# A change to a kernel

A Trainium2 kernel in raw Bass. Each change is traced through the code before it is run; then its result is given, and at the end why.

## The inputs

From the reference program:

~~~python
D_MODEL = 1024
BATCH = 1
SEQ = 256
DEPTH = 1
GLA_HEADS = 4
GLA_DK = D_MODEL // 16
GLA_DV = D_MODEL // 8
GLA_LOWRANK = 16
GLA_TAU = 16.0
GLA_CHUNK = 64
MOBA_HEADS = 4
MOBA_DH = 128
MOBA_BLOCK = 256
MOBA_TOPK = 3
MOBA_QCHUNK = 32
NUM_BUCKETS = 32
MAX_DISTANCE = 128
MAX_EXACT = NUM_BUCKETS // 2
D_FF = 2816
FFN_RES = 0.5
EPS = 1e-6
N_MOD = 9
GLA_QK_W = GLA_HEADS * GLA_DK
GLA_V_W = GLA_HEADS * GLA_DV
MOBA_W = MOBA_HEADS * MOBA_DH
IN_SIZES = (GLA_QK_W, GLA_QK_W, GLA_V_W, GLA_LOWRANK, GLA_V_W, MOBA_W, MOBA_W, MOBA_W, D_MODEL, D_MODEL)
IN_WIDTH = sum(IN_SIZES)
GDN_HEADS = 4
GDN_HEAD_DIM = 128
MLSTM_HEADS = 4
MLSTM_HEAD_DIM = 128
GDN_W = GDN_HEADS * GDN_HEAD_DIM
MLSTM_W = MLSTM_HEADS * MLSTM_HEAD_DIM
CONV_WIDTH = 4
GDN_CHUNK = 64
MLSTM_CHUNK = 64
PROJ_SIZES = (3 * GDN_W, GDN_W, GDN_HEADS, GDN_HEADS,
              2 * MLSTM_W, MLSTM_W, MLSTM_W, MLSTM_HEADS, MLSTM_HEADS)
PROJ_DIM = sum(PROJ_SIZES)
MEM_TOKENS = 256
XA_HEADS = 4
def setup_inputs(seed=0):
    out = dict(first_inputs(seed))
    for name, value in second_inputs(seed + 1).items():
        if name != "x":
            out[name + "_2"] = value
    return out
def setup_inputs(seed=0):
    import zlib
    import numpy as np
    out = dict(_drawn_inputs(seed))
    spreads = {}
    factors = {'b_ada': 4.973,
     'norm_ff1': 5.728,
     'norm_mix': 3.671,
     'b_gla_lr': 7.547,
     'gla_norm': 7.993,
     'rel_bias': 2.795,
     'norm_ff2': 5.901,
     'norm_mix_w_2': 6.364,
     'gdn_norm_w_2': 64.886,
     'mlstm_i_bias_2': 64.0,
     'mlstm_norm_w_2': 200.0,
     'norm_xa_w_2': 37.061,
     'norm_mem_w_2': 31.955,
     'norm_ffn_w_2': 200.0,
     'norm_final_w_2': 183.164}
    for name, (base, spread) in spreads.items():
        noise = np.random.default_rng([zlib.crc32(name.encode()), seed]).standard_normal(out[name].shape)
        drawn = base * np.exp(spread * noise) if base else spread * noise
        out[name] = __import__('jax').numpy.asarray(drawn.astype(out[name].dtype))
    for name, factor in factors.items():
        out[name] = (out[name] * factor).astype(out[name].dtype)
    return out
~~~

## The kernel

This version passes the check below. Parts that the changes do not touch are left out, as marked.

~~~python
import math
from contextlib import ExitStack
import numpy as np
import concourse.bass as bass
from concourse import mybir
F32 = mybir.dt.float32
F32R = mybir.dt.float32r
U32 = mybir.dt.uint32
ALU = mybir.AluOpType
ACT = mybir.ActivationFunctionType
AX = mybir.AxisListType.X
EPS = 1e-6
NEG = -1e30
SLOT = 1024
# ... lines 15 to 21 stand in the diff
class Queue:
    def __init__(self, eng, sem):
        self.eng, self.sem, self.n, self.seen = eng, sem, 0, {}
    def __call__(self, *tokens):
        need = {}
        stack = list(tokens)
        while stack:
# ... lines 29 to 34 left out
            sem, key, val = t
            if need.get(key, (None, 0))[1] < val:
                need[key] = (sem, val)
        for key, (sem, val) in need.items():
            if self.seen.get(key, 0) < val:
                self.eng.wait_ge(sem, val)
                self.seen[key] = val
        return self.eng
    def mark(self, ins):
        ins.then_inc(self.sem, 1)
        self.n += 1
        return (self.sem, id(self.sem), self.n)
    @property
    def last(self):
        return (self.sem, id(self.sem), self.n) if self.n else None
class DmaSem:
    def __init__(self, sem):
        self.sem, self.n = sem, 0
    def mark(self, ins):
        ins.then_inc(self.sem, 16)
        self.n += 16
        return (self.sem, id(self.sem), self.n)
# ... lines 57 to 60 left out
    def alloc(self, name, n):
        n = (n + 7) // 8 * 8
        assert name not in self.used, name
        self.free_list.sort(key=lambda x: x[0])
        for i in range(len(self.free_list)):
            a0, end, toks, j = self.free_list[i][0], self.free_list[i][0], [], i
            while j < len(self.free_list) and self.free_list[j][0] == end and end - a0 < n:
                end = self.free_list[j][1]
                toks = toks + self.free_list[j][2]
                j += 1
            if end - a0 >= n:
                last = self.free_list[j - 1]
                del self.free_list[i:j]
                if end > a0 + n:
                    self.free_list.append((a0 + n, end, last[2]))
                self.used[name] = (a0, a0 + n)
                return self.t[:, a0:a0 + n], toks
        raise MemoryError(f"{name} {n}: {sorted(self.free_list, key=lambda x: x[0])} {self.used}")
    def free(self, name, *toks):
        a, b = self.used.pop(name)
        self.free_list.append((a, b, [t for t in toks if t is not None]))
# ... lines 82 to 84 left out
    def take(self, n=1):
        for i in range(len(self.avail)):
            b = self.avail[i]
            run = [b + k for k in range(n)]
            if all(x in self.avail for x in run):
                for x in run:
                    self.avail.remove(x)
                return b, [self.tok.get(x) for x in run]
        raise MemoryError("banks")
    def ap(self, b, n=1):
        return self.ps[:, b * 512:(b + n) * 512]
    def give(self, b, n, *toks):
        for x in range(b, b + n):
            self.tok[x] = list(toks)
            self.avail.append(x)
def bc(ap, shape):
    return ap.broadcast_to(shape)
def build(nc, D, out, tap=None):
# ... lines 103 to 105 left out
def program(nc, D, out, ctx, tap):
    def sb(name, shape, dt=F32):
        return ctx.enter_context(nc.sbuf_tensor(name, shape, dt))
    def sem(name):
        return ctx.enter_context(nc.semaphore(name))
# ... lines 111 to 113 left out
    uhi = sb("uhi", [128, 2048], F32R)
    ulo = sb("ulo", [128, 2048], F32R)
    mhi = sb("mhi", [128, 2048], F32R)
    mlo = sb("mlo", [128, 2048], F32R)
    Ft = sb("Ft", [128, FSIZE])
    ps = ctx.enter_context(nc.psum_tensor("ps", [128, 4096], F32))
    V = Queue(nc.vector, sem("s_v"))
    A = Queue(nc.scalar, sem("s_a"))
    T = Queue(nc.tensor, sem("s_t"))
    P = Queue(nc.gpsimd, sem("s_p"))
    S = Queue(nc.sync, sem("s_s"))
    F = Arena(Ft, FSIZE)
    PB = Banks(ps)
    def load(name, dst, src, q=A, *toks):
        s = DmaSem(sem("d_" + name))
        return s.mark(q(*toks).dma_start(dst, src))
    cst, _ = F.alloc("cst", C_SIZE)
    t_cst = load("cst", cst[:, 0:C_SIZE], D["consts"])
    ident = cst[:, C_ID:C_ID + 128]
# ... lines 133 to 135 left out
    vec, _ = F.alloc("vec", 56)
    vecs = vec.rearrange("p (v k) -> p v k", v=7)
    t_vec = load("vec", vec, D["vecs"])
    cc, _ = F.alloc("cc", 8)
    t_cc = load("cc", cc, D["c"])
    bcol, _ = F.alloc("bcol", 72)
    t_bcol = load("bcol", bcol, D["b_ada_col"])
    bcol9 = bcol.rearrange("p (c k) -> p c k", c=9)
    ones, _ = F.alloc("ones", 128)
    t_ones = V.mark(V().memset(ones, 1.0))
    onescol = ones[:, 0:1]
    mhalf, _ = F.alloc("mhalf", 16)
    t_mhalf = P.mark(P().memset(mhalf, -0.5))
    stream = []
# ... lines 150 to 180 left out
    raw_sem = [DmaSem(sem(f"raw{i}")) for i in range(NRAW)]
    raw_free = [None] * NRAW
    loaded, prepped, freed_raw = {}, {}, set()
    spl_free = [None] * NSPL
    state = dict(load=0, prep=0, use=0, spl=0)
# ... lines 186 to 189 left out
    cact, _ = F.alloc("cact", 8)
    t_cact = A.mark(A(t_cc).activation(cact, cc, ACT.Silu))
    def pump_loads():
        while state["load"] < len(stream) and (
# ... lines 194 to 196 left out
            loaded[j] = raw_sem[s].mark(
# ... lines 198 to 203 left out
    def prep(j):
        kind = stream[j][0]
        src = raw[:, (j % NRAW) * SLOT:(j % NRAW + 1) * SLOT]
        if kind == "w":
            p = state["spl"] % NSPL
            state["spl"] += 1
            hi, lo = whi[:, p * SLOT:(p + 1) * SLOT], wlo[:, p * SLOT:(p + 1) * SLOT]
            t1 = A.mark(A(loaded[j], spl_free[p]).activation(hi, src, ACT.Copy))
            t2 = V.mark(V(loaded[j], spl_free[p], t1).tensor_tensor(lo, src, hi.bitcast(F32),
                                                                    ALU.subtract))
            spl_of[j] = (p, hi, lo, [t1, t2])
            free_raw(j, t2)
        elif kind == "ada":
            c, k = stream[j][2:]
            acc = accs[c % 2]
            if k == 0:
                assert c < 2 or c - 2 in ada_done
                t = V.mark(V(loaded[j], t_cact, acc_free[c % 2]).tensor_scalar(
                    acc, src, cact[:, 0:1], None, ALU.mult))
            else:
                t = V.mark(V(loaded[j], ada_tok[c][0]).scalar_tensor_tensor(
                    acc, src, cact[:, k:k + 1], acc, ALU.mult, ALU.add))
            ada_tok[c] = (t, k)
# ... lines 227 to 239 stand in the diff
            k = state["prep"]
            if k not in loaded:
                break
            prep(k)
            state["prep"] += 1
        assert j in spl_of, j
        return (j,) + spl_of[j]
# ... lines 247 to 250 left out
    def release(slot, tok):
        j, p = slot[0], slot[1]
        if p is None:
            free_raw(j, tok)
        else:
            spl_free[p] = tok
    pump_loads()
    modc, _ = F.alloc("modc", 72)
    modc9 = modc.rearrange("p (c k) -> p c k", c=9)
    gain, _ = F.alloc("gain", 24)
# ... lines 261 to 263 left out
        acc, ready = accs[c % 2], ada_tok[c][0]
# ... lines 265 to 305 left out
        st, junk, w, wj, toks = squares[name]
        toks[i] = A.mark(A(tok, w, wj, *toks.values()).activation(junk, src, ACT.Square, accum_out=st[:, i:i + 1]))
        return toks[i]
    def rms(src, name, src_tok):
# ... lines 310 to 313 left out
        st, junk, _, _, toks = squares.pop(name)
        F.free("junk_" + name, *toks.values())
        t = V.mark(V(*toks.values()).tensor_tensor(st[:, 4:6], st[:, 0:4:2], st[:, 1:4:2], ALU.add))
        t = V.mark(V(t).tensor_scalar(st[:, 4:6], st[:, 4:6], 1.0 / 1024, EPS, ALU.mult, ALU.add))
        t = P.mark(P(t, t_mhalf).tensor_tensor(st[:, 6:8], st[:, 4:6], mhalf[:, 0:2], ALU.pow))
        return st[:, 6:8], t
    def split_into(hi, lo, src, *toks):
# ... lines 321 to 332 stand in the diff
        for q in range(4):
            b, w = PB.take()
# ... lines 335 to 344 left out
            for k in (kk, kk + 1):
                d, oo = u[:, (k - kk) * 256:(k - kk + 1) * 256], o[:, (k - kk) * 256:(k - kk + 1) * 256]
                g1, s1 = gcol[:, k:k + 1], None if scol is None else scol[:, k:k + 1]
                if q % 2:
                    tv = V.mark(V(t, ctok, reads[1]).tensor_scalar(
                        d, oo, g1, s1, ALU.mult, ALU.bypass if s1 is None else ALU.add))
                elif s1 is None:
                    tv = A.mark(A(t, ctok, reads[0]).activation(d, oo, ACT.Copy, scale=g1))
                else:
                    tv = A.mark(A(t, ctok, reads[0]).activation(d, oo, ACT.Identity, scale=g1, bias=s1))
            ta = tv
            PB.give(b, 1, ta, tv)
            ts = split_into(hi[:, q * 512:(q + 1) * 512], lo[:, q * 512:(q + 1) * 512], u, ta, tv, war)
            reads[q % 2] = ts
# ... lines 359 to 366 stand in the diff
        for k in range(nk):
            a, b = w_hi[:, k * 128:(k + 1) * 128], w_lo[:, k * 128:(k + 1) * 128]
            x, y = x_hi[:, k * 256:(k + 1) * 256], x_lo[:, k * 256:(k + 1) * 256]
            T(wtok, ready[k], war).matmul(o, a, x, start=(k == 0), stop=False)
            T().matmul(o, a, y, start=False, stop=False)
            m = T().matmul(o, b, x, start=False, stop=(k == nk - 1))
        return T.mark(m)
    def row_part(o, w_hi, w_lo, x_hi, x_lo, r, ks, ready, wtok, nk, war=None):
        for i, k in enumerate(ks):
            a, b = w_hi[:, i * 512:(i + 1) * 512], w_lo[:, i * 512:(i + 1) * 512]
            x = x_hi[:, k * 256 + r * 128:k * 256 + r * 128 + 128]
            y = x_lo[:, k * 256 + r * 128:k * 256 + r * 128 + 128]
            T(wtok, ready[k], war).matmul(o, x, a, start=(k == 0), stop=False)
# ... lines 380 to 387 stand in the diff
            release(s, t)
            PB.give(b, 1, evac(i, PB.ap(b)[:, 0:256], t))
            if after:
                after()
    def proj_row(x_hi, x_lo, ready, evac, n, after=None):
# ... lines 393 to 407 left out
        def f(o, t):
            return A.mark(A(t, war).activation(dst, o, ACT.Copy, scale=scale))
        return f
    h_, _ = F.alloc("h", 2048)
    h = h_.rearrange("p (r n) -> p r n", r=2)
    t_h = load("x", h, D["x"].rearrange("(r p) n -> p r n", p=128))
    h_tok = [t_h]
    def residual(g, gtok, norm):
        toks = []
        def f(i, r, o, t):
            hv = h[:, r, i * 512:(i + 1) * 512]
            if g is None:
                t = V.mark(V(t, h_tok[0]).tensor_tensor(hv, o, hv, ALU.add))
# ... lines 421 to 430 stand in the diff
        return f, toks
    def row_bc(name, n, src):
        ap, w = F.alloc(name, n)
        return ap, load(name, ap[:, 0:n], bc(src, [128, n]), P, w)
# ... lines 435 to 441 left out
            t = col_tile(PB.ap(b)[:, 0:256], sl[2], sl[3], mhi, mlo, mem_kv["ready"], sl[4], war=w)
# ... lines 443 to 467 left out
    def ffn(which, name, after):
        nonlocal m_free
        g = which
        c0 = 3 * which
        while which == 0 and len(ada_done) < 2:
            advance()
            ada_poll()
# ... lines 475 to 480 stand in the diff
            accb.append(b)
            accw.append(w)
        sg = [F.alloc(f"sg{i}", 256) for i in range(2)]
# ... lines 484 to 490 stand in the diff
            for r in range(2):
                for n in range(2):
                    o = PB.ap(accb[2 * n + r])
                    x = mhi[:, p * 256 + r * 128:p * 256 + r * 128 + 128]
                    y = mlo[:, p * 256 + r * 128:p * 256 + r * 128 + 128]
                    a, bb = s[2][:, n * 512:(n + 1) * 512], s[3][:, n * 512:(n + 1) * 512]
# ... lines 497 to 517 stand in the diff
            pfree[f % 2] = hid[f]
# ... lines 519 to 524 left out
        for i in range(2):
# ... lines 526 to 534 stand in the diff
    def tapf(name, ap, toks):
# ... lines 536 to 542 stand in the diff
            for r in range(2):
                hv = h[:, r, n * 512:(n + 1) * 512]
                toks.append(V.mark(V(t, tg).scalar_tensor_tensor(
                    hv, hv, rs[:, r:r + 1], g[:, n * 512:(n + 1) * 512], ALU.mult, ALU.mult)))
# ... lines 547 to 550 left out
        h_tok[0] = toks
# ... lines 552 to 554 left out
        st, w2 = F.alloc("hn_st" + name, 4 * n_heads)
# ... lines 556 to 566 left out
    def step(gens):
        while gens:
            g = gens.pop(0)
            try:
                next(g)
            except StopIteration:
# ... lines 573 to 622 stand in the diff
                                            pattern=[[0, 4], [-1, 128]], channel_multiplier=1))
        return b4, t3
# ... lines 625 to 628 left out
        b, wb = PB.take()
# ... lines 630 to 638 left out
        ta = A.mark(A(t, w1_).activation(e1, o, ACT.Abs))
        ta = A.mark(A(ta).activation(e1, e1, ACT.Exp, scale=-1.0))
        ta = A.mark(A(ta).activation(e1, e1, ACT.Ln, bias=1.0))
        tv = V.mark(V(t, ta, w).scalar_tensor_tensor(la, o, 0.0, e1, ALU.min, ALU.subtract))
# ... lines 643 to 647 left out
        b, wb = PB.take()
# ... lines 649 to 655 left out
        tb = A.mark(A(t, w).activation(bT, o, ACT.Copy, scale=1.0 / 16.0))
# ... lines 657 to 678 left out
        _, t_last = products(gq, gk, [st["gq_tok"], st["gk_tok"]], mask8(ident))
        yield
        half, lv = 128, -1
# ... lines 682 to 727 left out
        toks = []
# ... lines 729 to 774 left out
    def moba(st):
        mq, mk, mv, b4, bt = st["mq"], st["mk"], st["mv"], st["bias"], st["bias_tok"]
        L_, w = F.alloc("L", 1536)
        L = L_.rearrange("p (h n) -> p h n", h=4)
        tl = []
        for hh in range(4):
# ... lines 781 to 804 left out
        t1 = V.mark(V(t).tensor_tensor(L[:, :, 0:128], L[:, :, 0:128],
                                       bc(sm[:, 16:20].unsqueeze(2), [128, 4, 128]), ALU.mult))
        t2 = V.mark(V(t).tensor_tensor(L[:, :, 128:384], L[:, :, 128:384],
                                       bc(sm[:, 20:24].unsqueeze(2), [128, 4, 256]), ALU.mult))
# ... lines 809 to 812 left out
        for hh in range(4):
# ... lines 814 to 843 left out
    wlr, _ = F.alloc("wlr", 256)
    wlr_tok = load("wlr", wlr[0:16, :], D["w_gla_lr"])
    bgl, _ = F.alloc("bgl", 256)
# ... lines 847 to 850 left out
    def block1_mix():
        st = {}
# ... lines 853 to 872 stand in the diff
        def ev(i, o, t):
            d, w = (gq, wq) if i < 2 else (gk, wk)
# ... lines 875 to 881 stand in the diff
            return st["gv_tok"]
        proj_row(uhi, ulo, ready, evv, 1)
# ... lines 884 to 887 left out
        for nm in ("mq", "mk"):
# ... lines 889 to 897 left out
        proj_row(uhi, ulo, ready, evmv, 1, after=tick)
        gens.append(moba(st))
        gog, gog3, w = view("gog", 2, 512)
        gn, tg = row_bc("gn", 128, D["gla_norm"])
# ... lines 902 to 905 left out
        proj_row(uhi, ulo, ready, evg, 1, after=tick)
        st["gog"], st["gog_raw"], st["gn"], st["gn_tok"] = gog, gg, gn, tg
        sg_, w = F.alloc("sg", 4096)
        sg = sg_.rearrange("p (c n i) -> p c n i", c=2, n=8)
# ... lines 910 to 913 left out
        proj_col(uhi, ulo, ready, evs, 16, after=tick)
# ... lines 915 to 918 left out
        half = [A.mark(A(tsg).activation(sg[:, :, 4 * i:4 * i + 4, :], sg[:, :, 4 * i:4 * i + 4, :],
                                         ACT.Sigmoid)) for i in range(2)]
        pr, wp = F.alloc("pr", 1024)
        mrg, wg = F.alloc("mrg", 512)
        free = [[wp, wg], [wp, wg]]
        mready, war = [], T.last
        for n in range(8):
# ... lines 926 to 942 left out
            tm = V.mark(V(tv).tensor_tensor(mrg[:, y:y + 256], pr[:, x:x + 256], pr[:, x + 256:x + 512],
# ... lines 944 to 950 left out
        for nm in ("pr", "mrg"):
# ... lines 952 to 955 left out
        f, toks = residual(G[1], g_tok[1], "ff2")
        proj_row(mhi, mlo, mready, f, 2)
        F.free("G1", V.last)
        h_tok[0] = toks
    def stage_cols(src, toks, name, hi, lo, war):
        ready = []
        uf, wu = F.alloc("uf_" + name, 1024)
        reads = [wu, wu]
        for q in range(4):
# ... lines 965 to 973 left out
            ta = A.mark(A(t, reads[q % 2]).activation(u, o, ACT.Copy))
            PB.give(b, 1, ta)
            ts = split_into(hi[:, q * 512:(q + 1) * 512], lo[:, q * 512:(q + 1) * 512], u, ta, war)
            reads[q % 2] = ts
            ready += [ts, ts]
# ... lines 979 to 991 stand in the diff
        ln = ln_.rearrange("p (r c) -> p r c", r=2)
        sc_, w3 = F.alloc("sc16", 64)
        t = V.mark(V(t, tb, w).tensor_tensor(X, o[:, 0:32].rearrange("p (r c) -> p r c", r=2),
                                             bc(b16[:, 0:16].unsqueeze(1), [128, 2, 16]), ALU.add))
        PB.give(b, 1, t)
        ta = A.mark(A(t, w2).activation(ln_, X_, ACT.Abs))
        ta = A.mark(A(ta).activation(ln_, ln_, ACT.Exp, scale=-1.0))
        te = A.mark(A(tb).activation(b16[:, 20:24], b16[:, 16:20], ACT.Exp))
        ta = A.mark(A(ta).activation(ln_, ln_, ACT.Ln, bias=1.0))
# ... lines 1001 to 1004 left out
        t1 = V.mark(V(ta, t, w3).scalar_tensor_tensor(la, x4(0), 0.0, l4(0), ALU.max, ALU.add))
        t1 = V.mark(V(t1, te).scalar_tensor_tensor(la, la, -1.0, bc(b16[:, 20:24].unsqueeze(2),
                                                                    [128, 4, 2]), ALU.mult, ALU.mult))
        t2 = V.mark(V(t).tensor_copy(li, x4(8)))
        t3 = V.mark(V(ta).scalar_tensor_tensor(lf, x4(12), 0.0, l4(12), ALU.min, ALU.subtract))
        t4 = A.mark(A(t, w3).activation(beta, x4(4), ACT.Sigmoid))
        F.free("X16", t4, t3)
        F.free("ln16", t3)
# ... lines 1013 to 1018 stand in the diff
        gl = o[:, 8:16].rearrange("p (h r) -> p h r", r=2)
        bb = o[:, 16:24].rearrange("p (r h) -> p r h", r=2)
        T(t1, t_cst, wb).matmul(o[:, 0:8], causal, sc_[:, 0:8], start=True, stop=True)
# ... lines 1022 to 1028 left out
        tg = V.mark(V(t).tensor_copy(gc, g))
# ... lines 1030 to 1032 left out
        ta = A.mark(A(tg).activation(be, gc, ACT.Exp))
# ... lines 1034 to 1036 left out
        st.update(gc=gc, be=be, kd=kd, sj=sj, bm=bm, gc_tok=tg, be_tok=tbe, kd_tok=tkd, sj_tok=tsj,
                  bm_tok=t6)
# ... lines 1039 to 1043 left out
        def f(i, o, t):
            p, c, q = pads[i % 2][0], cv[i % 2][0], tiles[i]
            t0 = A.mark(A(t, state_["pad"][i % 2]).activation(p[:, 3:259], o, ACT.Copy))
            tc = V.mark(V(t0, wt_tok, state_["cv"][i % 2]).tensor_scalar(
                c, p[:, 3:259], wt[:, q * 4 + 3:q * 4 + 4], None, ALU.mult))
            for k in (2, 1, 0):
                tc = V.mark(V(tc).scalar_tensor_tensor(c, p[:, k:k + 256], wt[:, q * 4 + k:q * 4 + k + 1],
                                                       c, ALU.mult, ALU.add))
            state_["pad"][i % 2] = tc
            ts = A.mark(A(tc, wd).activation(dst(i), c, ACT.Silu))
            state_["cv"][i % 2] = ts
            toks.append(ts)
            return t0
# ... lines 1057 to 1062 left out
        b, wb = PB.take(2)
# ... lines 1064 to 1074 left out
        x, toks = st["gx"], st["gx_tok"]
# ... lines 1076 to 1078 left out
        b, wb = PB.take()
# ... lines 1080 to 1086 left out
        tv = V.mark(V(t, w).tensor_scalar(rn[:, 0:16], o[:, 0:16], EPS, None, ALU.add))
        PB.give(b, 1, tv)
        tv = P.mark(P(tv, t_mhalf).tensor_tensor(rn[:, 32:48], rn[:, 0:16], mhalf, ALU.pow))
        tv = V.mark(V(tv).tensor_scalar(rn[:, 32:40], rn[:, 32:40], 128.0 ** -0.5, None, ALU.mult))
# ... lines 1091 to 1108 left out
        tv = V.mark(V(t, st["gc_tok"], w).tensor_tensor(m3(DT), m3(o), b8(sc[:, 32:40]), ALU.subtract))
# ... lines 1110 to 1113 left out
        tv = V.mark(V(tv).tensor_scalar(DT, DT, 0.0, None, ALU.min))
# ... lines 1115 to 1122 left out
        for dst, ww, rhs, rt, mask in ((at, w, kb, tk, levels[:, 7, :]), (qk, w2, q, tn[0], causal)):
# ... lines 1124 to 1141 left out
        t0 = P.mark(P(w1_, t_cst).tensor_copy(m3(tm), mask8f(ident)))
        t1 = P.mark(P(w2_, t_cst).tensor_copy(m3(tt), mask8f(ident)))
# ... lines 1144 to 1185 left out
        for nm in ("gat", "al0", "al1", "gy", "tm"):
# ... lines 1187 to 1190 left out
        b, wb = PB.take(2)
# ... lines 1192 to 1200 left out
        b, wb = PB.take(2)
# ... lines 1202 to 1212 left out
        b, wb = PB.take()
        for hh in range(4):
# ... lines 1215 to 1221 left out
        b, wb = PB.take()
        for hh in range(4):
# ... lines 1224 to 1230 left out
        b, wb = PB.take()
        for hh in range(4):
# ... lines 1233 to 1238 left out
        b, wb = PB.take()
        for hh in range(4):
# ... lines 1241 to 1247 left out
        b, wb = PB.take()
        for hh in range(4):
# ... lines 1250 to 1257 left out
        b, wb = PB.take()
        for hh in range(4):
# ... lines 1260 to 1266 left out
        for nm in ("gqk", "qd", "tt", "kbe", "kdr", "vb", "vn", "wT", "s1"):
# ... lines 1268 to 1270 left out
    def mlstm(st):
        x, toks, mv, mvt = st["mx"], st["mx_tok"], st["mlv"], st["mlv_tok"]
# ... lines 1273 to 1280 left out
        for hh in range(4):
# ... lines 1282 to 1287 left out
        E = E_.rearrange("p (h n) -> p h n", h=4)
        te = []
        for hh in range(4):
# ... lines 1291 to 1301 left out
        for hh in range(4):
# ... lines 1303 to 1341 left out
        t1 = V.mark(V(t, st["bm_tok"], w).tensor_tensor(r4(dn[:, 0:8]), r4(od[:, 8:16]), st["bm"],
                                                        ALU.add))
        ta = A.mark(A(t1).activation(dn[:, 8:16], dn[:, 0:8], ACT.Exp, scale=-1.0))
        t2 = A.mark(A(t, t1).activation(dn[:, 16:24], od[:, 0:8], ACT.Abs))
        PB.give(bd, 1, t2)
        t2 = V.mark(V(t2, ta).tensor_tensor(dn[:, 16:24], dn[:, 16:24], dn[:, 8:16], ALU.max))
        t2 = V.mark(V(t2).reciprocal(dn[:, 24:32], dn[:, 16:24]))
        mo, w = F.alloc("mh", 1024)
        res = []
        for r in range(2):
            b, tb = bn[r]
            tr = V.mark(V(t2, tb, w).tensor_tensor(
                mo[:, r * 512:(r + 1) * 512].rearrange("p (h d) -> p h d", h=4),
                PB.ap(b).rearrange("p (h d) -> p h d", h=4), b8(dn[:, 24 + 4 * r:28 + 4 * r], 4), ALU.mult))
            PB.give(b, 1, tr)
# ... lines 1357 to 1375 stand in the diff
        def tick():
            step(gens)
# ... lines 1378 to 1385 left out
        proj_row(uhi, ulo, ready, evz, 1, after=tick)
# ... lines 1387 to 1391 left out
        proj_col(uhi, ulo, ready, f, 8, after=tick)
        done()
        F.free("convw", V.last)
        _, mlv, w3 = view("mlv", 2, 512)
# ... lines 1396 to 1400 left out
        proj_row(uhi, ulo, ready, evv, 1, after=tick)
# ... lines 1402 to 1407 left out
        proj_row(uhi, ulo, ready, evo, 1, after=tick)
        F.free("mln", *mg)
        gens.append(mlstm(st))
        for _ in memory_kv():
# ... lines 1412 to 1420 left out
        toks = []
# ... lines 1422 to 1426 left out
        for nm in ("go", "mh", "gz", "mo", "sc16", "bm16"):
            F.free(nm, *toks)
        mready = stage_cols(mix, toks, "mixed", mhi, mlo, T.last)
        F.free("mixed", T.last)
# ... lines 1431 to 1436 stand in the diff
        q_, q, w = view("xq", 8, 256)
        tq = []
        def ev(i, o, t):
            tq.append(copy_evac(q[:, i, :], 1.0, w)(o, t))
            return tq[-1]
# ... lines 1442 to 1448 left out
        war = T.last
        hs = {}
        def scores(hh):
            b, wb = PB.take()
            o = PB.ap(b)
            for r in range(2):
                for d in range(2):
                    m = T(tq[2 * hh + d], mem_kv["tok"], wb).matmul(
                        o[:, r * 256:(r + 1) * 256], q[:, 2 * hh + d, r * 128:(r + 1) * 128],
                        kT[:, 2 * hh + d, :], start=(d == 0), stop=(d == 1))
            t = T.mark(m)
            o3 = o.rearrange("p (r n) -> p r n", r=2)
            c = 2 * hh
            t1 = V.mark(V(t, wsm).tensor_reduce(sm[:, c:c + 2], o3, AX, ALU.max))
            t1 = V.mark(V(t1).tensor_scalar(sm[:, c:c + 2], sm[:, c:c + 2], -1.0 / 16.0, None, ALU.mult))
            for r in range(2):
                ta = A.mark(A(t1, wp).activation(p[:, hh, r, :], o3[:, r, :], ACT.Exp,
                                                 bias=sm[:, c + r:c + r + 1], scale=1.0 / 16.0,
                                                 accum_out=sm[:, 8 + c + r:9 + c + r]))
            PB.give(b, 1, ta)
            t2 = V.mark(V(ta).reciprocal(sm[:, 16 + c:18 + c], sm[:, 8 + c:10 + c]))
            hs[hh] = V.mark(V(t2).tensor_tensor(p[:, hh], p[:, hh],
                                                bc(sm[:, 16 + c:18 + c].unsqueeze(2), [128, 2, 256]),
                                                ALU.mult))
        def values(hh):
            b, wb = PB.take()
            o = PB.ap(b)
            for mm in range(2):
                for r in range(2):
                    m = T(hs[hh], wb).transpose(o[:, mm * 256 + r * 128:mm * 256 + r * 128 + 128],
                                                p[:, hh, r, mm * 128:(mm + 1) * 128], ident)
            t = T.mark(m)
            t = A.mark(A(t, wpt).activation(pt[:, hh].rearrange("p m i -> p (m i)"), o, ACT.Copy))
            PB.give(b, 1, t)
            b, wb = PB.take()
            o = PB.ap(b)
            for d in range(2):
                for mm in range(2):
                    m = T(t, wb).matmul(o[:, d * 256:(d + 1) * 256],
                                        vR[:, mm, hh * 256 + d * 128:hh * 256 + d * 128 + 128],
                                        pt[:, hh, mm, :], start=(mm == 0), stop=(mm == 1))
            t = T.mark(m)
            t = A.mark(A(t, wo_, hs.get("o")).activation(otmp, PB.ap(b), ACT.Copy))
            PB.give(b, 1, t)
# ... lines 1493 to 1524 stand in the diff
        xn_, wx = F.alloc("xn", 2048)
        xn = xn_.rearrange("p (r n) -> p r n", r=2)
# ... lines 1527 to 1532 stand in the diff
        gb = [F.alloc(f"gb{i}", 1024) for i in range(NG)]
        gsem = [DmaSem(sem(f"gb{i}")) for i in range(NG)]
# ... lines 1535 to 1541 left out
        scs, sw = F.alloc("pscore", 512)
# ... lines 1543 to 1546 left out
        wk, ww = F.alloc("pwork", 1024)
# ... lines 1548 to 1566 left out
        def route(hh):
# ... lines 1568 to 1615 left out
            for half in range(2):
# ... lines 1617 to 1620 left out
                t1 = V.mark(V(t, fr["wk"], t_io).tensor_tensor(
                    w2, bc(pf.unsqueeze(2), [128, 32, 16]), bc(io.unsqueeze(1), [128, 32, 16]),
                    ALU.is_equal))
                t1 = V.mark(V(t1).tensor_tensor(w4, w4, bc(nf.unsqueeze(2), [128, 2, 16, 16]), ALU.mult))
# ... lines 1625 to 1642 left out
            t1 = V.mark(V(t1).tensor_tensor(g3, g3, bc(sm[:, 4:6].unsqueeze(2), [128, 2, 16]), ALU.mult))
            fr["sm"] = t1
            gate_tok[hh] = t1
        def gather(table, r, hh, s):
# ... lines 1647 to 1649 left out
            t = gsem[i].mark(P(id_tok[hh], gfree[i]).indirect_dma_start(
# ... lines 1651 to 1670 left out
        slots = [(r, s) for s in range(16) for r in range(2)]
        for _ in route(0):
            pass
        for hh in range(9):
# ... lines 1675 to 1687 left out
            if hh < 8:
                c = slice(hh * 32, (hh + 1) * 32)
                ta = A.mark(A(td, wgw).activation(wgt[:, c], dots[:, c], ACT.Gelu))
                dot_tok[hh] = V.mark(V(ta, gate_tok[hh]).tensor_tensor(wgt[:, c], wgt[:, c],
                                                                       gates[:, c], ALU.mult))
        toks = []
        for r in range(2):
            for n in range(2):
                hv = h[:, r, n * 512:(n + 1) * 512]
                b, _ = accb[r * 2 + n]
                t = V.mark(V(T.last, h_tok[0]).tensor_tensor(hv, hv, PB.ap(b), ALU.add))
                PB.give(b, 1, t)
                toks.append(t)
# ... lines 1701 to 1706 stand in the diff
    tapf("h2", h, h_tok[0])
    ffn(2, "ff2", "norm_final")
# ... lines 1709 to 1718 left out
    so = DmaSem(sem("s_out"))
# ... lines 1720 to 1740 left out
        half = 64 >> l
# ... lines 1742 to 1747 left out
    oh = np.zeros((32, 512), np.float32)
# ... lines 1749 to 1754 left out
        oh[b, col] = 1.0
# ... lines 1756 to 1817 left out
~~~

## The check

Each version is built for the chip and then run in the instruction-level simulator with its race detector on. The run must end, and the outputs must be finite and agree with the reference within bounds. A version can fail by a data race, a semaphore race, a deadlock, NaN or inf, wrong values, a read of memory that it has not written, or a refusal by the build. The simulator fills memory that was never written with NaN and refuses most reads of bytes that still belong to an earlier tile.

## Change 1, to the kernel above

~~~diff
--- before.py
+++ after.py
@@ -15,7 +15,7 @@
 NRAW = 6
 NSPL = 4
 LOOK = 2
-FSIZE = 29952
+FSIZE = 29632
 (C_ID, C_UP, C_LV, C_CA) = (0, 128, 640, 640 + 1024)
 C_SIZE = 640 + 1024 + 128
 V_FF1, V_MIX, V_FF2, V_MIX2, V_XA, V_MEM, V_FFN = range(7)
@@ -227,13 +227,23 @@
             free_raw(j, t)
         else:
             spl_of[j] = (None, src, None, [loaded[j]])
-    def next_slot():
+    def prefetch(count):
+        n, j = 0, state["use"]
+        while j < len(stream) and n < count:
+            n += stream[j][0] != "ada"
+            if state["prep"] <= j:
+                if j not in loaded:
+                    return
+                prep(j)
+                state["prep"] += 1
+            j += 1
+    def next_slot(look=LOOK):
         while stream[state["use"]][0] == "ada":
             state["use"] += 1
         j = state["use"]
         state["use"] += 1
         n, upto_j = 0, j
-        while upto_j < len(stream) - 1 and n < LOOK:
+        while upto_j < len(stream) - 1 and n < look:
             upto_j += 1
             n += stream[upto_j][0] != "ada"
         while state["prep"] <= upto_j:
@@ -321,12 +331,13 @@
         t1 = A.mark(A(*toks).activation(hi, src, ACT.Copy))
         t2 = V.mark(V(t1, *toks).tensor_tensor(lo, src, hi.bitcast(F32), ALU.subtract))
         return [t1, t2]
-    def norm_cols(src, src_tok, gcol, scol, ctok, name, hi, lo, war, want_row=None):
+    def norm_cols(src, src_tok, gcol, scol, ctok, name, hi, lo, war, want_row=None, ahead=3):
         rs, t = rms(src, name, src_tok)
         dgr_, wd = F.alloc("dgr_" + name, 256)
         dgr = dgr_.rearrange("p (r n) -> p r n", r=2)
         td = [V.mark(V(t, wd, t_cst).tensor_scalar(dgr[:, r, :], ident, rs[:, r:r + 1], None, ALU.mult))
               for r in range(2)]
+        prefetch(ahead)
         uf, wu = F.alloc("uf_" + name, 1024)
         ready = []
         reads = [wu, wu]
@@ -359,8 +370,9 @@
             ready += [ts, ts]
         F.free("uf_" + name, *reads[0], *reads[1])
         F.free("dgr_" + name, T.last)
-        F.free("rs_" + name, V.last)
-        if want_row is not None:
+        if want_row is None:
+            F.free("rs_" + name, V.last)
+        else:
             want_row(rs, t)
         return ready
     def col_tile(o, w_hi, w_lo, x_hi, x_lo, ready, wtok, nk=8, war=None):
@@ -380,8 +392,28 @@
             T().matmul(o, x, b, start=False, stop=False)
             m = T().matmul(o, y, a, start=False, stop=(k == nk - 1))
         return T.mark(m)
-    def proj_col(x_hi, x_lo, ready, evac, n, war=None, after=None):
-        for i in range(n):
+    def col_group(n, x_hi, x_lo, ready):
+        slots = [next_slot(NSPL - 1 - i) for i in range(n)]
+        banks = [PB.take() for _ in range(n)]
+        toks = []
+        for q in range(4):
+            for s, (b, w) in zip(slots, banks):
+                o = PB.ap(b)[:, 0:256]
+                for k in (2 * q, 2 * q + 1):
+                    a, c = s[2][:, k * 128:(k + 1) * 128], s[3][:, k * 128:(k + 1) * 128]
+                    x, y = x_hi[:, k * 256:(k + 1) * 256], x_lo[:, k * 256:(k + 1) * 256]
+                    T(s[4], ready[k], w).matmul(o, a, x, start=(k == 0), stop=False)
+                    T().matmul(o, a, y, start=False, stop=False)
+                    m = T().matmul(o, c, x, start=False, stop=(k == 7))
+                if q == 3:
+                    toks.append(T.mark(m))
+                    release(s, toks[-1])
+        return [(b, PB.ap(b)[:, 0:256], t) for (b, _), t in zip(banks, toks)]
+    def proj_col(x_hi, x_lo, ready, evac, n, war=None, after=None, group=0):
+        if group:
+            for i, (b, o, t) in enumerate(col_group(group, x_hi, x_lo, ready)):
+                PB.give(b, 1, evac(i, o, t))
+        for i in range(group, n):
             s = next_slot()
             b, w = PB.take()
             t = col_tile(PB.ap(b)[:, 0:256], s[2], s[3], x_hi, x_lo, ready, s[4], war=w)
@@ -421,10 +453,12 @@
                 toks.append(t)
                 square(norm, 2 * r + i, hv, t)
                 return t
-            tmp, w = F.alloc("restmp", 512)
+            nm = f"restmp{r}{i}"
+            tmp, w = F.alloc(nm, 512)
             t1 = V.mark(V(t, gtok, w).tensor_tensor(tmp, o, g[:, i * 512:(i + 1) * 512], ALU.mult))
-            t2 = V.mark(V(t1, h_tok[0]).tensor_tensor(hv, hv, tmp, ALU.add))
-            F.free("restmp", t2)
+            E = V if i else P
+            t2 = E.mark(E(t1, h_tok[0]).tensor_tensor(hv, hv, tmp, ALU.add))
+            F.free(nm, t2)
             toks.append(t2)
             square(norm, 2 * r + i, hv, t2)
             return t1
@@ -475,6 +509,7 @@
         ada_poll()
         ready = norm_cols(h, h_tok, gain3[:, g, :], modc9[:, c0, :], [mod_tok[c0], mod_tok[c0 + 1]],
                           name, uhi, ulo, T.last)
+        first = col_group(3, uhi, ulo, ready)
         accb, accw = [], []
         for _ in range(4):
             b, w = PB.take()
@@ -484,7 +519,7 @@
         pr = [F.alloc(f"pr{i}", 256) for i in range(2)]
         sfree, pfree = [sg[0][1], sg[1][1]], [pr[0][1], pr[1][1]]
         hfree = [m_free] * 4
-        hid = {}
+        hid, down_tok = {}, [None, None]
         def down(f):
             s = next_slot()
             p = f % 4
@@ -497,21 +532,35 @@
                     T(s[4], hid[f], accw[2 * n + r]).matmul(o, x, a, start=(f == 0), stop=False)
                     T().matmul(o, x, bb, start=False, stop=False)
                     m = T().matmul(o, y, a, start=False, stop=(f == 21))
-            t = T.mark(m)
-            release(s, t)
-            hfree[p] = t
+                down_tok[r] = T.mark(m)
+            release(s, down_tok[1])
+            hfree[p] = down_tok[1]
         for f in range(22):
-            b, w = PB.take()
-            o = PB.ap(b)
-            for half in range(2):
-                s = next_slot()
-                t = col_tile(o[:, half * 256:(half + 1) * 256], s[2], s[3], uhi, ulo, ready, s[4], war=w)
-                release(s, t)
-            ta = A.mark(A(t, sfree[f % 2]).activation(sg[f % 2][0], o[:, 0:256], ACT.Silu))
-            tv = V.mark(V(t, ta, pfree[f % 2]).tensor_tensor(pr[f % 2][0], o[:, 256:512], sg[f % 2][0],
-                                                             ALU.mult))
+            if first:
+                parts = [first.pop(0) for _ in range(min(2, len(first)))]
+            else:
+                parts = []
+            if len(parts) < 2:
+                b, w = PB.take()
+                for half in range(len(parts), 2):
+                    s = next_slot()
+                    o = PB.ap(b)[:, half * 256:(half + 1) * 256]
+                    t = col_tile(o, s[2], s[3], uhi, ulo, ready, s[4], war=w)
+                    release(s, t)
+                    parts.append((b, o, t))
+            (bg, og, tg), (bu, ou, tu) = parts
+            ta = A.mark(A(tg, tu, sfree[f % 2]).activation(sg[f % 2][0], og, ACT.Silu))
+            tv = V.mark(V(tu, ta, pfree[f % 2]).tensor_tensor(pr[f % 2][0], ou, sg[f % 2][0], ALU.mult))
             sfree[f % 2] = tv
-            PB.give(b, 1, ta, tv)
+            PB.give(bg, 1, ta, tv)
+            if bu != bg:
+                PB.give(bu, 1, tv)
+            if f == 1 and which == 0:
+                bias.extend(make_bias())
+                sw_tok.extend(split_into(sw_hi[:, :], sw_lo[:, :], sw, t_sw))
+                F.free("sw", *sw_tok)
+            if f == 1 and which == 2:
+                early_loads()
             p = f % 4
             hid[f] = split_into(mhi[:, p * 256:(p + 1) * 256], mlo[:, p * 256:(p + 1) * 256],
                                 pr[f % 2][0], tv, hfree[p])
@@ -526,9 +575,9 @@
             F.free(f"sg{i}", sfree[i])
             F.free(f"pr{i}", *pfree[i])
         f, toks = residual(G[g], g_tok[g], after)
-        for n in range(2):
-            for r in range(2):
-                tr = f(n, r, PB.ap(accb[2 * n + r]), T.last)
+        for r in range(2):
+            for n in range(2):
+                tr = f(n, r, PB.ap(accb[2 * n + r]), down_tok[r])
                 PB.give(accb[2 * n + r], 1, tr)
         F.free(f"G{g}", V.last)
         h_tok[0] = toks
@@ -536,7 +585,7 @@
         if tap:
             tap(name, ap, S, toks)
     def final_rows(name, after=None):
-        g, tg = row_bc("g_" + name, 1024, D[name])
+        g, tg = early[name]
         rs, t = rms(h, name, h_tok[0])
         toks = []
         for n in range(2):
@@ -573,50 +622,44 @@
                 continue
             gens.append(g)
             return
-    def small_rows(name, ready):
-        w, ww = F.alloc("sw_" + name, 128)
-        t = load("sw_" + name, w, D[name], S, ww)
-        ts = split_into(sw_hi[:, :], sw_lo[:, :], w, t, T.last)
-        F.free("sw_" + name, *ts)
+    sw_hi = sb("sw_hi", [128, 256], F32R)
+    sw_lo = sb("sw_lo", [128, 256], F32R)
+    sw, _ = F.alloc("sw", 256)
+    t_sw = [load(f"sw{i}", sw[:, i * 128:(i + 1) * 128], D[n]) for i, n in enumerate(("w_in_glr", "w_in2_16"))]
+    sw_tok = []
+    def small_cols(i, ready):
         b, wb = PB.take()
-        o = PB.ap(b)
-        for r in range(2):
-            for k in range(8):
-                x = uhi[:, k * 256 + r * 128:k * 256 + r * 128 + 128]
-                y = ulo[:, k * 256 + r * 128:k * 256 + r * 128 + 128]
-                a, bb = sw_hi[:, k * 16:k * 16 + 16], sw_lo[:, k * 16:k * 16 + 16]
-                T(ready[k], ts, wb).matmul(o[:, r * 16:r * 16 + 16], x, a, start=(k == 0), stop=False)
-                T().matmul(o[:, r * 16:r * 16 + 16], x, bb, start=False, stop=False)
-                m = T().matmul(o[:, r * 16:r * 16 + 16], y, a, start=False, stop=(k == 7))
+        o = PB.ap(b)[0:16, 0:256]
+        for k in range(8):
+            x, y = uhi[:, k * 256:(k + 1) * 256], ulo[:, k * 256:(k + 1) * 256]
+            c = slice(i * 128 + k * 16, i * 128 + k * 16 + 16)
+            T(ready[k], sw_tok, wb).matmul(o, sw_hi[:, c], x, start=(k == 0), stop=False)
+            T().matmul(o, sw_hi[:, c], y, start=False, stop=False)
+            m = T().matmul(o, sw_lo[:, c], x, start=False, stop=(k == 7))
         return b, o, T.mark(m)
-    sw_hi = sb("sw_hi", [128, 128], F32R)
-    sw_lo = sb("sw_lo", [128, 128], F32R)
     def make_bias():
         oh, w = F.alloc("oh", 512)
-        toh = load("oh", oh[0:32, :], D["buckets"], A, w)
+        toh = load("oh", oh[0:32, :], D["buckets"], P, w)
         rb, w = F.alloc("rb", 8)
-        trb = load("rb", rb[0:32, 0:4], D["rel_bias_t"], A, w)
-        fb, wf = F.alloc("fb", 2048)
-        toks = []
-        for hh in range(4):
-            b, w = PB.take()
-            t = T.mark(T(toh, trb, w).matmul(PB.ap(b), bc(rb[0:32, hh:hh + 1], [32, 128]), oh[0:32, :],
-                                             start=True, stop=True))
-            t = A.mark(A(t, wf).activation(fb[:, hh * 512:(hh + 1) * 512], PB.ap(b), ACT.Copy))
-            PB.give(b, 1, t)
-            toks.append(t)
+        trb = load("rb", rb[0:32, 0:4], D["rel_bias_t"], P, w)
+        fb, wf = F.alloc("fb", 512)
+        b, w = PB.take()
+        t = T.mark(T(toh, trb, w).matmul(PB.ap(b)[0:4, :], rb[0:32, 0:4], oh[0:32, :], start=True, stop=True))
+        t = A.mark(A(t, wf).activation(fb[0:4, :], PB.ap(b)[0:4, :], ACT.Copy))
+        PB.give(b, 1, t)
         F.free("oh", T.last)
         F.free("rb", T.last)
         skew = D["skew"]
         s = DmaSem(sem("d_skew"))
-        t = s.mark(A(toks).dma_start(skew, fb))
+        t = s.mark(P(t).dma_start(skew.rearrange("p (h n) -> h p n", h=4),
+                                  bc(fb[0:4, :].unsqueeze(1), [4, 128, 512])))
         F.free("fb", t)
         bias, wb = F.alloc("bias", 1536)
         b4 = bias.rearrange("p (h n) -> p h n", h=4)
         s2 = DmaSem(sem("d_skew2"))
         for r, base, off, n in ((0, 255, 0, 128), (1, 127, 128, 256)):
             src = bass.AP(skew.tensor, skew.offset + base, [(2047, 128), (512, 4), (1, n)])
-            t2 = s2.mark(A(t, wb).dma_start(b4[:, :, off:off + n], src))
+            t2 = s2.mark(P(t, wb).dma_start(b4[:, :, off:off + n], src))
         for off in (0, 256):
             t3 = P.mark(P(t2).affine_select(out=b4[:, :, off:off + 128], in_=b4[:, :, off:off + 128],
                                             compare_op=ALU.is_ge, fill=NEG, base=0,
@@ -853,20 +896,7 @@
         ada_poll()
         ready = norm_cols(h, h_tok[0], gain3[:, 1, :], modc9[:, 3, :], [mod_tok[3], mod_tok[4]],
                           "mix", uhi, ulo, T.last)
-        st["bias"], st["bias_tok"] = make_bias()
-        b, o, t = small_rows("w_in_glr", ready)
-        gr, w = F.alloc("gr", 32)
-        t = A.mark(A(t, w).activation(gr, o[:, 0:32], ACT.Copy))
-        PB.give(b, 1, t)
-        b, wb = PB.take()
-        o = PB.ap(b)
-        for r in range(2):
-            m = T(t, t_cst, wb).transpose(o[0:16, r * 128:(r + 1) * 128], gr[:, r * 16:r * 16 + 16], ident)
-        t = T.mark(m)
-        F.free("gr", t)
-        st["glrT"], w = F.alloc("glrT", 256)
-        st["glr_tok"] = A.mark(A(t, w).activation(st["glrT"][0:16, :], o[0:16, 0:256], ACT.Copy))
-        PB.give(b, 1, st["glr_tok"])
+        st["bias"], st["bias_tok"] = bias
         gq, _, wq = view("gq", 2, 256)
         gk, _, wk = view("gk", 2, 256)
         st["gq"], st["gk"] = gq, gk
@@ -875,7 +905,11 @@
             t = copy_evac(d[:, (i % 2) * 256:(i % 2) * 256 + 256], 0.125 if i < 2 else 1.0, w)(o, t)
             st["gq_tok" if i < 2 else "gk_tok"] = t
             return t
-        proj_col(uhi, ulo, ready, ev, 4)
+        proj_col(uhi, ulo, ready, ev, 4, group=3)
+        b, o, t = small_cols(0, ready)
+        st["glrT"], w = F.alloc("glrT", 256)
+        st["glr_tok"] = A.mark(A(t, w).activation(st["glrT"][0:16, :], o, ACT.Copy))
+        PB.give(b, 1, st["glr_tok"])
         _, st["gv"], wv = view("gv", 2, 512)
         def evv(i, r, o, t):
             st["gv_tok"] = copy_evac(st["gv"][:, r, :], 1.0, wv)(o, t)
@@ -979,13 +1013,19 @@
         F.free("uf_" + name, reads[0], reads[1])
         return ready
     def scalars16(st, ready):
-        b16, w = F.alloc("b16", 24)
-        t0 = P.mark(P(w).memset(b16, 0.0))
-        s = DmaSem(sem("d_b16"))
-        for c, nm in ((0, "gdn_dt_bias_2"), (8, "mlstm_i_bias_2"), (12, "mlstm_f_bias_2"),
-                      (16, "gdn_a_log_2")):
-            tb = s.mark(P(t0).dma_start(b16[:, c:c + 4], bc(D[nm], [128, 4])))
-        b, o, t = small_rows("w_in2_16", ready)
+        b16, tb = early["b16"]
+        b, o, t = small_cols(1, ready)
+        xt, w = F.alloc("x16t", 256)
+        t = A.mark(A(t, w).activation(xt[0:16, :], o, ACT.Copy))
+        PB.give(b, 1, t)
+        yield
+        b, wb = PB.take()
+        o = PB.ap(b)
+        for r in range(2):
+            m = T(t, t_cst, wb).transpose(o[:, r * 16:r * 16 + 16], xt[0:16, r * 128:(r + 1) * 128],
+                                          ident[0:16, 0:16])
+        t = T.mark(m)
+        F.free("x16t", t)
         X_, w = F.alloc("X16", 32)
         X = X_.rearrange("p (r c) -> p r c", r=2)
         ln_, w2 = F.alloc("ln16", 32)
@@ -1013,6 +1053,7 @@
         F.free("b16", t1)
         st.update(la=la, beta=beta, li=li, lf=lf, la_tok=t1, beta_tok=t4, li_tok=t2, lf_tok=t3,
                   sc=sc_, v=v)
+        yield
         b, wb = PB.take()
         o = PB.ap(b)
         g = o[:, 0:8].rearrange("p (h r) -> p h r", r=2)
@@ -1357,19 +1398,34 @@
             res.append(tr)
         F.free("dn", *res)
         st["mh"], st["mh_tok"] = mo, res
+    early = {}
+    def early_loads():
+        early["norm_final"] = row_bc("g_norm_final", 1024, D["norm_final"])
+        wt, w = F.alloc("convw", 80)
+        early["conv"] = wt, load("convw", wt, D["conv_w"], P, w)
+        early["gn"] = row_bc("gdnn", 128, D["gdn_norm_w_2"])
+        early["mn"] = row_bc("mln", 512, D["mlstm_norm_w_2"])
+        b16, w = F.alloc("b16", 24)
+        t0 = P.mark(P(w).memset(b16, 0.0))
+        s = DmaSem(sem("d_b16"))
+        for c, nm in ((0, "gdn_dt_bias_2"), (8, "mlstm_i_bias_2"), (12, "mlstm_f_bias_2"),
+                      (16, "gdn_a_log_2")):
+            tb = s.mark(P(t0).dma_start(b16[:, c:c + 4], bc(D[nm], [128, 4])))
+        early["b16"] = b16, tb
     def block2_mix():
         st = {}
-        wt, w = F.alloc("convw", 80)
-        wt_tok = load("convw", wt, D["conv_w"], P, w)
-        gn, tgn = row_bc("gdnn", 128, D["gdn_norm_w_2"])
-        mn, tmn = row_bc("mln", 512, D["mlstm_norm_w_2"])
+        wt, wt_tok = early["conv"]
+        gn, tgn = early["gn"]
+        mn, tmn = early["mn"]
         ready = norm_cols(h, h_tok[0], vecs[:, V_MIX2, :], None, t_vec, "mix2", uhi, ulo, T.last)
-        scalars16(st, ready)
         gx, w = F.alloc("gx", 3072)
         st["gx"], st["gx_tok"] = gx, []
         f, done = conv_evac(list(range(12)), lambda i: gx[:, i * 256:(i + 1) * 256], wt, wt_tok, w,
                             st["gx_tok"])
-        proj_col(uhi, ulo, ready, f, 12)
+        sc16 = [scalars16(st, ready)]
+        proj_col(uhi, ulo, ready, f, 12, after=lambda: step(sc16), group=3)
+        while sc16:
+            step(sc16)
         done()
         memory_norm()
         gens = [gdn(st)]
@@ -1431,6 +1487,13 @@
         f, tk = residual(None, None, "xa")
         proj_row(mhi, mlo, mready, f, 2)
         h_tok[0] = tk
+    def peer_loads():
+        early["ffn_row"] = row_bc("ffn_row", 1024, D["norm_ffn_w_row"])
+        sk, w = F.alloc("subk", 2048)
+        early["subk"] = sk, load("subk", sk, D["sub_keys"], P, w)
+        io, w = F.alloc("iota16", 16)
+        early["iota16"] = io, load("iota16", io, D["iota16"], P, w)
+        early["norm_final_w_2"] = row_bc("g_norm_final_w_2", 1024, D["norm_final_w_2"])
     def cross_attention():
         ready = norm_cols(h, h_tok[0], vecs[:, V_XA, :], None, t_vec, "xa", uhi, ulo, T.last)
         kT, vR = mem_kv["k"], mem_kv["v"]
@@ -1493,32 +1556,34 @@
             ts = split_into(mhi[:, hh * 512:(hh + 1) * 512], mlo[:, hh * 512:(hh + 1) * 512], otmp, t, war)
             hs["o"] = ts
             oready[2 * hh] = oready[2 * hh + 1] = ts
-        for n in range(4):
+        for i, (b, o, t) in enumerate(col_group(3, uhi, ulo, ready)):
+            PB.give(b, 1, ev(i, o, t))
+        for n in range(6):
             for i in (2 * n, 2 * n + 1):
-                s = next_slot()
-                b, wb = PB.take()
-                t = col_tile(PB.ap(b)[:, 0:256], s[2], s[3], uhi, ulo, ready, s[4], war=wb)
-                release(s, t)
-                PB.give(b, 1, ev(i, PB.ap(b)[:, 0:256], t))
-            scores(n)
-            if n:
-                values(n - 1)
-        values(3)
+                if 3 <= i < 8:
+                    s = next_slot()
+                    b, wb = PB.take()
+                    t = col_tile(PB.ap(b)[:, 0:256], s[2], s[3], uhi, ulo, ready, s[4], war=wb)
+                    release(s, t)
+                    PB.give(b, 1, ev(i, PB.ap(b)[:, 0:256], t))
+            if 1 <= n < 5:
+                scores(n - 1)
+            if n >= 2:
+                values(n - 2)
         for nm in ("xq", "xp", "xpt", "xsm"):
             F.free(nm, T.last, V.last)
         F.free("xo", hs["o"])
         F.free("kT", T.last)
         F.free("vR", T.last)
+        peer_loads()
         f, tk = residual(None, None, "ffn")
         proj_row(mhi, mlo, oready, f, 2)
         h_tok[0] = tk
     def peer():
         NG = 12
-        gw, tgw = row_bc("ffn_row", 1024, D["norm_ffn_w_row"])
-        sk, w = F.alloc("subk", 2048)
-        t_sk = load("subk", sk, D["sub_keys"], P, w)
-        io, w = F.alloc("iota16", 16)
-        t_io = load("iota16", io, D["iota16"], P, w)
+        gw, tgw = early["ffn_row"]
+        sk, t_sk = early["subk"]
+        io, t_io = early["iota16"]
         hold = {}
         ready = norm_cols(h, h_tok[0], vecs[:, V_FFN, :], None, t_vec, "ffn", uhi, ulo, T.last,
                           want_row=lambda rs, t: hold.update(rs=rs, t=t))
@@ -1527,6 +1592,7 @@
         t_row = [V.mark(V(wx, tgw, hold["t"]).scalar_tensor_tensor(
             xn[:, r, :], h[:, r, :], hold["rs"][:, r:r + 1], gw, ALU.mult, ALU.mult)) for r in range(2)]
         F.free("ffn_row", *t_row)
+        F.free("rs_ffn", *t_row)
         accb = []
         for _ in range(4):
             accb.append(PB.take())
@@ -1701,6 +1767,7 @@
         for i in range(NG):
             F.free(f"gb{i}", gfree[i])
         h_tok[0] = toks
+    bias = []
     ffn(0, "ff1", "mix")
     tapf("h1", h, h_tok[0])
     block1_mix()
~~~

### Trace

1. The hunks, in order.
   - `FSIZE` goes from 29952 to 29632 columns.
   - `prefetch` is new; `next_slot` takes `look`. These touch the split slots `whi`/`wlo` (NSPL 4) and raw slots (NRAW 6).
   - `norm_cols` prefetches 3 slots; `rs_` is kept when `want_row` is given.
   - `col_group` is new: n slots and n banks, interleaved over k. `proj_col` gets `group`.
   - `residual` uses names `restmp{r}{i}`, and the add for i=0 moves to P.
   - `ffn`: a group of 3 precedes `accb`; `down_tok` per r; `make_bias`, the `sw` split and `early_loads` run at f == 1.
   - `final_rows` takes its row from `early`.
   - `small_rows` becomes `small_cols`; `sw_hi`/`sw_lo` grow to 256 columns; `make_bias` uses 4 partitions and the P queue.
   - `block1_mix`, `scalars16` (now a generator), `block2_mix`, `cross_attention`, `peer` follow suit.

2. SBUF total. The arena loses 320 columns and `sw_hi`/`sw_lo` gain 128 each, so the net is 64 fp32 columns less per partition. Total space is no worse.

3. Does `col_group` overrun the four split slots? `slots = [next_slot(NSPL - 1 - i) for i in range(n)]`, with first slot j0 and only weight slots counted. Call 0 has look 3 and prepares through j0+3; call 1 has look 2, through (j0+1)+2 = j0+3; call 2 has look 1, again j0+3. Four slots are live. Slot j0+3 shares its index with j0-1, whose `release` was already emitted, so `spl_free[p]` holds the right token. The next plain `next_slot()` takes j0+3 and prepares to j0+5, reusing j0 and j0+1, both released at q == 3. No overrun.

4. `prefetch(3)` prepares at most three non-ada entries from `use`. Every `next_slot` leaves `prep` past its own j, so `prep >= use` and `state["prep"] <= j` first holds at equality; the counter stays right. The `norm_cols` calls stand where no slot is held. An entry not loaded returns early, harmlessly. Could it trip `assert c < 2 or c - 2 in ada_done`? The wait loop `len(ada_done) < 2` precedes the ff1 call, so c = 2 and 3 may start; reaching c = 4 would need sixteen ada entries within about four weights. The stream lines are left out, so this is a small residue.

5. Can a wait name a later instruction? Tokens exist only after their instruction is marked, and each queue runs in emission order, so every wait points back. Moving the bias DMAs to P cannot form a cycle.

6. PSUM in `ffn`. `first` takes 3 banks and `accb` 4: seven of eight.
   - f=0 pops two, with different banks; `ta` waits `tg, tu`, `tv` waits `tu, ta`, and both banks are given back.
   - f=1 pops the third and takes one bank, running `half` = 1 only, in columns 256:512; both go back through `if bu != bg`. Only then does `make_bias` take a bank.
   - f=2..21 use one bank with two completed groups in sequence, as before. The second `start` clears bits only, not the first group's data, by the Trainium skill's PSUM page.

7. The tail of `down`: `down_tok[r] = T.mark(m)` sits after the n loop. Does V reading the r=0 accumulators collide with T writing r=1? r=0 owns `accb[0]` and `accb[2]`, r=1 owns `accb[1]` and `accb[3]`, and each is a separate bank. The last f overwrites both tokens before the residual loop. Ordered and disjoint.

8. `residual` on P: `E.tensor_tensor(hv, hv, tmp, ALU.add)` has three SBUF operands, legal for GpSimd. It waits `t1`, a V instruction that waited the matmuls, so earlier readers of `h` are behind it. `toks` carries the P token and `square` waits on it. `restmp` is freed with `t2`; G is read only by V, so `V.last` still covers it.

9. `make_bias` values. `lhsT = rb[0:32, 0:4]` gives out[h, n] in 4 partitions, the row formerly replicated to 128. The DMA writes `skew` viewed h, p, n from `fb[0:4]` repeated along a zero step on a later dim, not on the partition. Every destination element is named once. The strided read peaks at 127*2047 + 127 + 1536 + 255 = 261887, below 128*2048 = 262144, so it stays inside written bytes. `P(t, wb)` waits the write's full 16; the two reads share `s2`, and the token used is 32. `fb` is written and read only in rows 0:4.

10. `small_cols`: columns `i*128 + k*16` match the two 128-column loads into `sw`. It waits `sw_tok`, filled at f == 1 of the first ffn, long before use. Output [16, 256] is already the transposed low-rank block, so dropping the transpose for `glrT` is right. `sw` ignores its arena tokens; at that set-up point no free is visible ahead of it.

11. `scalars16`: the transpose takes `xt[0:16, r*128:...]`, K = 16, with `ident[0:16, 0:16]`, to [128, 16] at columns r*16, the same layout as the old `o[:, 0:32]`. T waits the ScalarE copy. Three resumptions finish it; `after` fires for i = 3..11, nine times, and `while sc16` drains any rest before `gens = [gdn(st)]`. The name `w` is rebound by `X16` before V uses it. `b16` is awaited at the fourth DMA's 64.

12. Cross attention. The group covers i = 0..2. n=1 does i=3 then scores(0), needing `tq[0]`, `tq[1]`. n=3 does 6 and 7, then scores(2) and values(1). n=4 does scores(3) and values(2); n=5 does values(3). Every `hs[hh]` is set one trip before `values`.

13. `early` names: `norm_final`, `conv`, `gn`, `mn`, `b16` are filled in ffn 2; `ffn_row`, `subk`, `iota16`, `norm_final_w_2` before `peer`. The arena names stay `g_norm_final`, `gdnn`, `mln`, so the old frees match. `rs_ffn` is now freed after `t_row`, closing an early free.

14. Arena space. `g_norm_final_w_2` now lives through `peer`, 1024 more columns with 320 fewer to hold them. Printed `peer` pieces (constants about 2176, h, xn, subk at 2048 each, gb 12288, pscore, pwork, the row) come to roughly 23200; other allocations are left out, so the total cannot be formed.

15. Weighing: no printed line gives a fault. The riskiest new access is the four-slot preparation in `col_group`, closed by `NSPL - 1 - i` and `release` at q == 3. What remains is a build refusal from arena space or the ada assert, both resting on unseen lines. The forecast is a pass.

Verdict before the run: it passes the check (chance of passing: 80 in 100).

### Result

The version passed the check.

## Why change 1 passed

A near version failed with a data race:

~~~text
RaceCondition: Single-core race (core 0)
WRITE(Ft) without proper synchronization with prior op READ(Ft) which is DVE instruction #835, but this WRITE is only synchronized with DVE instructions through #834.
Prior Instruction I-10579 : DVE TensorScalarPtr wait:S[s_v]>=834 out=[dt.float32@Ft_set+10112:[[29632, 128], [1, 1024]]] in=[dt.float32@Ft_set+4224:[[29632, 128], [1, 1024]], dt.float32@Ft_set+3118:[[29632, 128], [1, 1]], dt.float32@Ft_set+2072:[[29632, 128], [1, 1024]]] op0=AluOpType.mult reverse0=False op1=AluOpType.mult reverse1=False apply_transpose=False is_tensor_scalar_addr=False is_scalar_tensor_tensor=True is_tensor_tensor_scan=False negate_second_output=False  update:S[s_v]++1
[cut]
~~~

From that version to this one:

~~~diff
--- before.py
+++ after.py
@@ -371,6 +371,7 @@
         F.free("uf_" + name, *reads[0], *reads[1])
         F.free("dgr_" + name, T.last)
-        F.free("rs_" + name, V.last)
-        if want_row is not None:
+        if want_row is None:
+            F.free("rs_" + name, V.last)
+        else:
             want_row(rs, t)
         return ready
@@ -1592,4 +1593,5 @@
             xn[:, r, :], h[:, r, :], hold["rs"][:, r:r + 1], gw, ALU.mult, ALU.mult)) for r in range(2)]
         F.free("ffn_row", *t_row)
+        F.free("rs_ffn", *t_row)
         accb = []
         for _ in range(4):
~~~

The place most easily broken is the arena life of `rs` in `peer`. `norm_cols` returns it through `want_row`, and `t_row` reads it afterwards as `hold["rs"][:, r:r + 1]`. This version skips the free inside `norm_cols` when `want_row` is given and adds `F.free("rs_ffn", *t_row)` after both readers. `alloc` hands those tokens to the next owner.

The near version ran `F.free("rs_" + name, V.last)` first. Its message shows DVE #835 waiting `S[s_v]>=834`, a fused multiply with scalar at `Ft_set+3118`, a `[1, 1]` read. Its shape and operands are those of `t_row` at r = 0. The later write is ordered only through #834, which fits `V.last` at that free. The 1024-wide row at 2072 was freed with `*t_row`, and the repair moves only the free of `rs`, so the raced bytes are the scalar's; the writer is cut from the message.

The rule comes from code and message: tokens given to `free` must cover every reader, including one emitted later.

The kernel before the change held the same early free and passed. What protected it is not printed; likely another layout or another wait of the later owner. `F.free("ffn_row", *t_row)` covers the other row.

On a chip. No chip run of this version is shown, and a pass in the simulator leaves that open.

The trace in hindsight. Step 13 meets the decisive line: `rs_ffn` "is now freed after `t_row`, closing an early free". It does so in one clause, without following `V.last` or the next owner, and step 15 names `col_group` as riskiest instead. Step 3's looks 3, 2, 1, step 9's 261887 and step 11's nine calls recount correctly. Steps 4 (stream), 10 (set-up frees) and 14 (arena total) rested on left-out lines; the pass settles the ada assert and the arena space for this build.

To carry over. When a buffer is handed to a caller through a callback, check that its arena free comes after the caller's last read and carries that reader's token, not the queue's `last` at the hand-over.
